# A change to a kernel

A Trainium2 kernel in raw Bass. Each change is traced through the code before it is run; then its result is given, and at the end why.

## The inputs

From the reference program:

~~~python
D_MODEL = 1024
BATCH = 1
SEQ = 256
DEPTH = 1
N_META = 16
BLOCK = 128
PREFIX = BLOCK
N_PAD = PREFIX - N_META
ATT_HEADS = 16
ATT_KV_HEADS = 2
ATT_GROUP = ATT_HEADS // ATT_KV_HEADS
ATT_HEAD_DIM = 64
WINDOW = 128
RET_HEADS = 4
RET_KEY_DIM = 128
RET_VALUE_DIM = 256
ATT_Q_W = ATT_HEADS * ATT_HEAD_DIM
ATT_KV_W = ATT_KV_HEADS * ATT_HEAD_DIM
RET_QK_W = RET_HEADS * RET_KEY_DIM
RET_V_W = RET_HEADS * RET_VALUE_DIM
GATE_W = 2 * D_MODEL
SPLIT_POINTS = (ATT_Q_W,
                ATT_Q_W + ATT_KV_W,
                ATT_Q_W + 2 * ATT_KV_W,
                ATT_Q_W + 2 * ATT_KV_W + RET_QK_W,
                ATT_Q_W + 2 * ATT_KV_W + 2 * RET_QK_W,
                ATT_Q_W + 2 * ATT_KV_W + 2 * RET_QK_W + RET_V_W,
                ATT_Q_W + 2 * ATT_KV_W + 2 * RET_QK_W + 2 * RET_V_W)
IN_WIDTH = ATT_Q_W + 2 * ATT_KV_W + 2 * RET_QK_W + 2 * RET_V_W + GATE_W
N_EXPERTS = 32
TOP_K = 4
D_FF = 1024
SWIGLU_ALPHA = 1.702
SWIGLU_LIMIT = 7.0
EPS = 1e-5
def setup_inputs(seed: int = 0) -> dict:
    key = jax.random.key(seed)
    ks = jax.random.split(key, 20)
    f32 = jnp.float32
    nrm = lambda k, s, sc: jax.random.normal(k, s, f32) * sc
    return {
        "x": nrm(ks[0], (BATCH, SEQ, D_MODEL), 1.0),
        "meta_tokens": nrm(ks[1], (N_META, D_MODEL), 1.0),
        "mix_norm_gain": 1.0 + nrm(ks[2], (DEPTH, D_MODEL), 0.02),
        "w_in": nrm(ks[3], (DEPTH, D_MODEL, IN_WIDTH), D_MODEL ** -0.5),
        "q_norm_gain": 1.0 + nrm(ks[4], (DEPTH, ATT_HEAD_DIM), 0.02),
        "k_norm_gain": 1.0 + nrm(ks[5], (DEPTH, ATT_HEAD_DIM), 0.02),
        "attn_sinks": nrm(ks[6], (DEPTH, ATT_HEADS), 0.5),
        "w_attn_branch": nrm(ks[7], (DEPTH, ATT_Q_W, D_MODEL), ATT_Q_W ** -0.5),
        "w_ret_branch": nrm(ks[8], (DEPTH, RET_V_W, D_MODEL), RET_V_W ** -0.5),
        "w_out": nrm(ks[9], (DEPTH, D_MODEL, D_MODEL), D_MODEL ** -0.5),
        "ffn_norm_gain": 1.0 + nrm(ks[10], (DEPTH, D_MODEL), 0.02),
        "w_router": nrm(ks[11], (DEPTH, D_MODEL, N_EXPERTS), D_MODEL ** -0.5),
        "b_router": nrm(ks[12], (DEPTH, N_EXPERTS), 0.01),
        "w_gate_up": nrm(ks[13], (DEPTH, N_EXPERTS, D_MODEL, 2 * D_FF), D_MODEL ** -0.5),
        "b_gate_up": nrm(ks[14], (DEPTH, N_EXPERTS, 2 * D_FF), 0.01),
        "w_down": nrm(ks[15], (DEPTH, N_EXPERTS, D_FF, D_MODEL), D_FF ** -0.5),
        "b_down": nrm(ks[16], (DEPTH, N_EXPERTS, D_MODEL), 0.01),
    }
def setup_inputs(seed=0):
    import zlib
    import numpy as np
    out = dict(_drawn_inputs(seed))
    spreads = {}
    factors = {'q_norm_gain': 6.981,
     'k_norm_gain': 4.021,
     'b_router': 3.115,
     'b_gate_up': 8.0,
     'b_down': 8.0}
    for name, (base, spread) in spreads.items():
        noise = np.random.default_rng([zlib.crc32(name.encode()), seed]).standard_normal(out[name].shape)
        drawn = base * np.exp(spread * noise) if base else spread * noise
        out[name] = __import__('jax').numpy.asarray(drawn.astype(out[name].dtype))
    for name, factor in factors.items():
        out[name] = (out[name] * factor).astype(out[name].dtype)
    return out
~~~

## The kernel

This version passes the check below. Parts that the changes do not touch are left out, as marked.

~~~python
from contextlib import ExitStack
import numpy as np
import concourse.bass as bass
from concourse import mybir
F32 = mybir.dt.float32
I32 = mybir.dt.int32
U32 = mybir.dt.uint32
ALU = mybir.AluOpType
ACT = mybir.ActivationFunctionType
AX = mybir.AxisListType
P = 128
D = 1024
KC = D // P
META, TOK = 16, 256
ALL = META + TOK
BLK = 128
HEADS, DH = 16, 64
PAIRS = HEADS // 2
RH, RDK, RDV = 4, 128, 256
EXPERTS, TOPK, FF = 32, 4, 1024
# ... lines 21 to 25 left out
UCOL = 256
CAP = 64
# ... lines 28 to 37 left out
P1, P6, P7, P5, P3, P4, P2 = range(7)
# ... lines 39 to 72 left out
STEPS, UNIT_OF, FREE_AFTER = step_table()
AT = {c: i for i, c in enumerate(STEPS)}
# ... lines 75 to 80 left out
    at = 0
# ... lines 82 to 90 left out
    at = 0
# ... lines 92 to 100 left out
        at, n = CONST_COLS[name]
# ... lines 102 to 130 left out
def build(nc, xT, mix_w, consts, params, b_down, w_gate_up, w_down, out):
    with ExitStack() as ctx:
# ... lines 133 to 143 left out
        def cut(reg, at, shape, parts=P):
# ... lines 145 to 151 left out
        x_sb = cut(region(KC * ALL), 0, (KC, ALL))
# ... lines 153 to 167 left out
        gate_sb, e_out = cut(r_gate, 0, (2, 2 * TOK)), cut(r_gate, 0, (D,))
# ... lines 169 to 191 left out
        meta_pair = cut(r_p, 2 * TOK, (2 * META,))
# ... lines 193 to 197 left out
        sel, selw, selwT = cut(r_p, 0, (2, 2 * CAP)), cut(r_p, 256, (2, 2 * CAP)), cut(r_p, 512, (TOK,))
# ... lines 199 to 215 left out
        q_norm, q_rho, q_slope = (cut(small, 32 * i, (2, PAIRS, 2)) for i in range(3))
        v_tok = region(2)
        gain_rows = region(KC)
# ... lines 219 to 242 left out
        def quarter(h, n=QUARTER):
            return slice(QUARTER * h, QUARTER * h + n)
# ... lines 245 to 249 left out
        gain_split, gain_by_half = (cut(r_rq, 16 * EXPERTS + KC * i, (2, KC // 2)) for i in range(2))
        slopes = const("slopes").rearrange("p (b j x) -> p b j x", b=2, x=2)
        ps = ctx.enter_context(nc.psum_tensor("ps", [P, 8, 512], F32))
        PROJ, SCORE, PT_META, PT, PV = 0, 2, 4, 5, 7
        COUNT, WT, LOGIT = 2, 6, 3
        GATE, UP, DOWN, ADD, Y = 0, 2, 4, 6, 4
        folded, folded_sq = ps[:, COUNT, TOK:TOK + 2 * EXPERTS], ps[:, PROJ, 0:2]
        totals = ps[:, UP + 1, TOK:TOK + EXPERTS]
        add_ps = ps[:, ADD:ADD + 2, :].rearrange("p b (c t) -> p b c t", t=TOK)
# ... lines 259 to 266 left out
        early_in, params_in, late_in, bdown_in = sem("early_in"), sem("params_in"), sem("late_in"), sem("bdown_in")
# ... lines 268 to 274 left out
        proj_done, proj_read = sem("proj_done"), sem("proj_read")
        k_sq, k_stat, k_root = sem("k_sq"), sem("k_stat"), sem("k_root")
        k_ready, v_turned, v_ready = sem("k_ready"), sem("v_turned"), sem("v_ready")
        q_sq, q_stat, q_root, q_ready = sem("q_sq"), sem("q_stat"), sem("q_root"), sem("q_ready")
# ... lines 279 to 293 left out
        rows_ready = sem("rows_ready")
# ... lines 295 to 303 left out
        bias_split, bias_in, added = sem("bias_split"), sem("bias_in"), sem("added")
# ... lines 305 to 310 left out
        summed, stored = sem("summed"), sem("stored")
# ... lines 312 to 320 left out
            return landed[u % NP], 16 * (u // NP + 1)
        def unit_weights(u):
            return unit_place(u).rearrange("p (k n) -> p k n", k=KC)
        u_norm = ring[:, 10].rearrange("p (k t) -> p k t", k=KC)
        w_sums = ring[:, 6:9].rearrange("p i (j k n) -> p i j k n", j=2, k=HALF)
        u_sums = ring[:, 9].rearrange("p (s k t) -> p s k t", s=4, k=HALF)
        y_sums = ring[:, 11].rearrange("p (s k t) -> p s k t", s=4, k=HALF)
        in_tmp, in_p, in_att, in_norm = r_tmp[:, 1024:], r_p[:, 7 * TOK:], r_att, ring[:, 10]
        def partial(n):
# ... lines 330 to 335 stand in the diff
            of, at = (ring[:, 11], VALUE_AT + i * ALL) if i < 7 else (tmp[:, 0], VALUE_AT)
            return of[:, at + first:at + first + n]
        def tile_operand(kind):
            of = u_norm if kind in ("rg", "ga", "gr") else attT
            return yT if kind == "wr" else of.rearrange("p k (b t) -> p k b t", b=2)
        def tile_sums(kind):
            return y_sums if kind in ("wa", "wr") else u_sums
        def tile_weights(n):
            u = UNIT_OF[TILES[n] + (0,)]
# ... lines 345 to 385 left out
        def _(sp):
            for h in range(2):
                sp.dma_start(x_sb[:, 4 * h:4 * h + 4], xT[:, 4 * h:4 * h + 4]).then_inc(x_in[h], 16)
# ... lines 389 to 417 left out
            def behind_values():
                sp.wait_ge(proj_done, AT[("rv", KC - 1)] + 1)
# ... lines 420 to 426 left out
            def behind_attention():
                sp.wait_ge(proj_read, AT[("wa", 1, P2)] + 1)
                first_unit(1)
            def behind_sums():
                sp.wait_ge(proj_done, AT[("gr", 1, P4)] + 1)
                first_unit(2)
            def first_units():
                sp.wait_ge(proj_done, AT[("wr", 1, P4)] + 1)
                first_unit(3)
                sp.wait_ge(proj_done, AT[("wr", 1, P2)] + 1)
# ... lines 437 to 471 left out
            def last_down_units(m, odd, lap, first_q, pieces):
                for n in range(4):
# ... lines 474 to 477 left out
                    if n == 3 and pieces == 2:
                        for jj in range(2):
                            part = slice(jj * D, (jj + 1) * D)
                            sp.dma_start(dst[:, :, part], src[:, :, part]).then_inc(tail_landed[jj], 16)
# ... lines 482 to 484 left out
            for u in range(1, NU):
                if u in early_units:
                    early_units[u]()
                if u == NP:
                    sp.wait_ge(bias_split, 1)
                    to = param("b_gate_up").rearrange("p (j n) -> p j n", j=4)
                    for a in range(4):
                        for j in range(4):
                            sp.dma_start(to[QUARTER * a:QUARTER * (a + 1), j], b_gu_by_row[j:P:4, a]).then_inc(bias_in, 16)
                    for a in range(2):
                        for j in range(2):
                            sp.dma_start(gain_by_half[64 * a:64 * (a + 1), j], gain_split[j:P:2, a]).then_inc(bias_in, 16)
# ... lines 497 to 503 left out
            over = sp.value_load(over_i[0:1, :], min_val=0, max_val=48)
            last_m = sp.compute_val(over + 14)
            with sp.Fori(2, last_m, 2) as m:
                lap_0 = sp.compute_val(m & 15)
                lap_1 = sp.compute_val((m + 1) & 15)
                lap_2 = sp.compute_val((m + 2) & 15)
                pair_units(m, 0, lap_1, lap_0)
                pair_units(m + 1, 1, lap_2, lap_1)
# ... lines 512 to 521 stand in the diff
            def project(c, halfway=None, features=range(KC), final=True):
                kind, i = STEPS[c]
                u = UNIT_OF[kind, i]
                if features[0] == 0:
                    if c == 0:
                        pe.wait_ge(first_landed, 16)
                    elif CHUNKS[2 * u] == (kind, i):
                        pe.wait_ge(*unit_landed(u))
                    if READ_AHEAD[c]:
                        pe.wait_ge(proj_read, READ_AHEAD[c])
                half = CHUNKS[2 * u:2 * u + 2].index((kind, i))
                w = unit_weights(u)
                for k in features:
# ... lines 535 to 540 left out
                    else:
                        rhs = u_sb[:, k, META:ALL]
                    columns = ALL if kind in ("k", "v", "rk", "rv") else TOK
                    last = mm(ps[:, PROJ + BANK[c], 0:columns], w[:, k, half * P:(half + 1) * P], rhs,
                              start=(k == 0), stop=(final and k == features[-1]), skip_group_check=True)
                return last
            def multiply(kind, t, g):
                c, n, u = AT[kind, t, g], TILES.index((kind, t)), UNIT_OF[kind, t, g]
# ... lines 549 to 551 left out
                if g == P1:
                    pe.wait_ge(*unit_landed(u))
                    if kind in ("rg", "ga", "gr"):
                        pe.wait_ge(u_normal, 1)
                    elif kind == "wa":
                        pe.wait_ge(att_read, PAIRS)
# ... lines 558 to 560 left out
                elif g == P6:
                    pe.wait_ge(x_summed, {"rg": 1, "ga": 1, "gr": 1, "wa": 2, "wr": 3}[kind])
# ... lines 563 to 576 left out
                pe.wait_ge(proj_read, READ_AHEAD[c])
                for k in range(HALF):
                    last = mm(ps[:, PROJ + BANK[c], 0:UCOL], left[:, k], right[:, k], start=(k == 0), stop=(k == HALF - 1),
# ... lines 580 to 590 left out
            def mix_stats():
                for k in range(KC):
                    if k == 4:
                        for _ in range(2):
                            mm(ps[:, PROJ + 1, 0:TOK], one_in[:, 0:P], one_in, start=True, stop=True)
# ... lines 596 to 598 left out
                    last = mm(ps[QUARTER * a:QUARTER * (a + 1), SCORE, 0:ALL], one_in[:, 0:QUARTER], xsq[:, k], start=(k < 4),
                              stop=(k >= 4), skip_group_check=True)
                last.then_inc(part_stat, 1)
            def mix_stats_folded():
                pe.wait_ge(part_copied, 1)
                mm(ps[:, SCORE, 0:ALL], one_in[:, 0:P], r_mix, start=True, stop=True).then_inc(mix_stat, 1)
                pe.wait_ge(landed[0], 16)
            def mix_roots_by_token():
                pe.wait_ge(mix_root, 1)
                pe.wait_ge(early_in, 16)
                for b in range(2):
                    last = mm(ps[:, PV, 32 + b:33 + b], root[0:1, META + b * BLK:META + (b + 1) * BLK],
                              ones[0:1, 0:1], start=True, stop=True)
                last.then_inc(mix_stat, 1)
            def q_stats(g):
# ... lines 614 to 617 left out
                for a in range(4):
                    last = mm(ps[quarter(a), PV, g * TOK:(g + 1) * TOK], con[:, at:at + QUARTER], q_squares[:, a],
# ... lines 620 to 629 left out
            def scores(j):
                if j == 0:
                    pe.wait_ge(proj_read, AT[("rq", 0)])
# ... lines 633 to 635 left out
                heads = (slice(0, DH), slice(DH, P))
                for x, f in enumerate(heads):
                    near = slice(BLK, ALL) if x == 0 else slice(0, B1K)
                    mm(ps[:, SCORE + x, 0:B1K], qT[f, j, 0:BLK], k_two[f, near], start=True, stop=True)
                for x, f in enumerate(heads):
                    last = mm(ps[:, SCORE + x, B1K:SCW], qT[f, j, BLK:TOK], k_two[f, :], start=True, stop=True)
                last.then_inc(scored, 1)
            def turn_probs(j):
# ... lines 644 to 648 left out
                keys = ((0, 2 * B1K + BLK, 2 * B1K), (B1K + META, 2 * B1K + B2K + META, 2 * B1K + B2K + B1K))
                for x in range(2):
                    for c, at in enumerate(keys[x]):
                        last = turn(ps[:, PT + x, c * BLK:(c + 1) * BLK], prob[:, j % 2, at:at + BLK], ident)
                last.then_inc(turned, 1)
            def attend(j):
                if j == 0:
                    pe.wait_ge(v_ready, 1)
                    pe.wait_ge(q_root, 2)
# ... lines 658 to 660 left out
                mm(ps[:, PV, 0:TOK], v_meta, probT_meta, start=True, stop=False, skip_group_check=True)
                heads = (slice(0, DH), slice(DH, P))
                for x, f in enumerate(heads):
                    mm(ps[f, PV, 0:TOK], v_kv[:, 0, f], probT[:, 3 * x:3 * x + 2], start=False, stop=False,
                       skip_group_check=True)
                for x, f in enumerate(heads):
                    last = mm(ps[f, PV, BLK:TOK], v_kv[:, 1, f], probT[:, 3 * x + 2], start=False, stop=True,
                              skip_group_check=True)
                last.then_inc(att_done, 1)
            def turn_value(i):
                bank = PT_META + i % 2
                if i == 0:
                    pe.wait_ge(zeros_set, 2)
                    pe.wait_ge(proj_read, AT[("rv", 2 * RH - 1)] + 1)
# ... lines 675 to 678 left out
                turn(ps[:, bank, 2 * P:3 * P], value_columns(i, META + BLK, BLK), ident).then_inc(rv_turned, 1)
            def ret_scores(h):
                if h == 0:
                    pe.wait_ge(score_read, PAIRS)
# ... lines 683 to 729 left out
            mm(ps[:, PT + 1, 0:ALL], const("heads2"), sq[:, 0, 0:ALL], start=True, stop=True).then_inc(k_stat, 1)
            pe.wait_ge(proj_read, AT[("v", 0)] + 1)
            turn(ps[0:QUARTER, PT_META, 0:P], meta_pair, ident)
            turn(ps[:, PT, 0:P], tmp[:, 1, META:META + BLK], ident)
            turn(ps[:, PT, P:2 * P], tmp[:, 1, META + BLK:ALL], ident).then_inc(v_turned, 1)
# ... lines 735 to 812 left out
            multiply("wr", 1, P6)
# ... lines 814 to 824 left out
            def route(g, n):
                pe.wait_ge(router_gained, 1)
                pe.wait_ge(proj_read, AT[("out", 4 * g + n - 1)] + 1)
                for i in range(n):
                    mm(ps[EXPERTS * i:EXPERTS * (i + 1), LOGIT, 0:TOK], w_rt[:, 4 * g + i], x_sb[:, 4 * g + i, META:ALL],
                       start=(g == 0), stop=(g == 1 or i == 3), skip_group_check=True)
                pe.wait_ge(h_sq, 4 * g + n)
                for i in range(n):
                    last = mm(ps[EXPERTS * i:EXPERTS * (i + 1), COUNT, 0:TOK], ones[:, 0:EXPERTS], hsq[:, i],
# ... lines 834 to 838 left out
            project(AT[("out", 0)], None, early, False)
            pe.wait_ge(merged_ready, 8)
            turn_merged(SCORE, (4, 5), (0,))
            project(AT[("out", 1)], None, early, False)
            pe.wait_ge(merged_copied, 5)
            for k in range(2):
                project(AT[("out", k)], None, late).then_inc(proj_done, 1)
            for k in range(2, KC):
                whole(AT[("out", k)], route_seventh if k == 7 else None)
                if k == 5:
                    route(0, 4).then_inc(routed, 1)
            def h_of(k, t):
                return x_sb[:, k, META + t * P:META + (t + 1) * P]
# ... lines 852 to 857 left out
            for t in range(2):
                mm(folded_sq[:, t:t + 1], part_sq[:, t * P:(t + 1) * P], fold[:, 0:1], start=(t == 0), stop=False,
                   skip_group_check=True)
            pe.wait_ge(logit_read, 1)
            for t in range(2):
                mm(folded[:, t * EXPERTS:(t + 1) * EXPERTS], part_logit[:, t * P:(t + 1) * P], fold, start=(t == 0),
                   stop=False, skip_group_check=True)
            pe.wait_ge(h_sq, KC)
            for t in range(2):
                last = mm(folded_sq[:, t:t + 1], hsq[:, 3, t * P:(t + 1) * P], ones[:, 0:1], start=False, stop=True,
                          skip_group_check=True)
            last.then_inc(h_folded, 1)
            pe.wait_ge(proj_read, NS)
            for t in range(2):
                last = mm(folded[:, t * EXPERTS:(t + 1) * EXPERTS], h_of(KC - 1, t), w_rt[:, KC - 1],
# ... lines 873 to 877 left out
            mm(ps[:, COUNT, 0:2 * EXPERTS], const("tri"), chosen.rearrange("p t e -> p (t e)"), start=True, stop=False,
               skip_group_check=True)
            mm(ps[:, COUNT, EXPERTS:2 * EXPERTS], ones, chosen[:, 0], start=False, stop=True,
               skip_group_check=True).then_inc(counted, 1)
            for t in range(2):
                last = mm(totals, ones, chosen[:, t], start=(t == 0), stop=(t == 1))
            last.then_inc(totalled, 1)
            def gather_rows(bank, k, at=None):
                bank, at = (bank + k // 4, k % 4) if at is None else (bank, at)
                for t in range(2):
                    last = mm(ps[:, bank, at * P:(at + 1) * P], u2tok[:, t, k * P:(k + 1) * P], sel[:, t],
# ... lines 889 to 896 left out
            halves = (slice(0, CAP), slice(CAP, 2 * CAP))
# ... lines 898 to 901 left out
            def gate_up_both(j, home, columns, bank=GATE, second_half=None, last_of_pair=False):
# ... lines 903 to 906 left out
                for b in range(4):
# ... lines 908 to 914 left out
                    for x, half in enumerate(halves):
                        at = x * 2048 + b * 512
                        rows = split_place(x, b * 512, b * 512 + 512) if home is None else w[:, at:at + 512]
                        last = mm(ps[half, bank + b], columns(j)[:, half], rows, start=(j == 0), stop=(j == 7))
# ... lines 919 to 921 left out
            def gate_up(i, where, columns, second_half):
                w = [landed_unit(where(2 * i + x)) for x in range(2)]
                for jj in range(2):
                    j = 2 * i + jj
                    for b in range(4):
# ... lines 927 to 929 left out
                        for x, half in enumerate(halves):
                            last = mm(ps[half, GATE + b], columns[:, j, half], w[x][:, at:at + 512],
# ... lines 932 to 934 left out
            def turn_hidden(n):
                pe.wait_ge(gates_copied, n + 1)
                pe.wait_ge(ups_copied, n + 1)
                for c in range(16):
                    last = turn(ps[:, GATE + c // 4, (c % 4) * P:(c % 4 + 1) * P], gu_raw[:, c], ident)
                last.then_inc(gu_turned, 1)
            def turn_weighted(m, before=None):
# ... lines 942 to 944 left out
                elif not isinstance(m, int):
                    pe.wait_ge(added, 4 * m - 5 if before is None else before)
                for t in range(2):
                    last = turn(ps[:, ADD, t * P:(t + 1) * P], selw[:, t], ident)
                last.then_inc(selw_turned, 1)
            def down_step(w, g, j, b, x):
                k = 4 * g + j
                return mm(ps[halves[x], DOWN + b], e_act[:, k, halves[x]], w[:, j * D + b * 512:j * D + (b + 1) * 512],
                          start=(k == 0), stop=(k == 7))
            def down(g, w):
                for b in range(2):
                    for j in range(4):
                        for x in range(2):
                            last = down_step(w[x], g, j, b, x)
                            if b == 1 and j == 3:
                                last.then_inc(dn_used, 1)
# ... lines 961 to 974 stand in the diff
                        for x in range(2):
                            k = 4 * g + 2 * i + jj
                            at = 2048 * x + 1024 * jj + 512 * b
                            last = mm(ps[halves[x], DOWN + b], e_act[:, k, halves[x]], w[:, at:at + 512],
                                      start=(k == 0), stop=(k == 7))
                    if b == 0 and k == 7:
                        last.then_inc(first_half, 1)
                if 1 in rows:
                    last.then_inc(dn_used, 1)
            def add_back(m):
# ... lines 985 to 987 left out
                for b in range(4):
                    if not (first_sum and b < 2):
                        pe.wait_ge(added, 4 * m + b - 5)
                    for c in range(2):
                        at = (2 * b + c) * P
                        if first_sum:
                            mm(add_ps[:, b % 2, c], b_dn[:, at:at + P], wgtT, start=True, stop=False)
                            mm(add_ps[:, b % 2, c], e_out_0[:, at:at + P], selwT_0, start=False, stop=False)
                        last = mm(add_ps[:, b % 2, c], e_out[:, at:at + P], selwT, start=not first_sum, stop=True)
                    last.then_inc(summed, 1)
            def gather_some(bank, chunks, arrived):
                for at, c in enumerate(chunks):
# ... lines 1000 to 1038 left out
            def pair(m, odd=None, last_pair=False):
# ... lines 1040 to 1070 left out
                if not last_pair:
                    pe.wait_ge(sel_ready, m + 3)
                    pe.wait_ge(gate_read, m + 2)
                    gather(GATE)
# ... lines 1075 to 1085 left out
            last_m = pe.compute_val(over + 14)
            with pe.Fori(2, last_m, 2) as m:
                pair(m, 0)
                pair(m + 1, 1)
            pair(last_m, 0, True)
            pe.wait_ge(act_ready, last_m + 2)
            pe.wait_ge(eout_ready, 2 * last_m + 2)
            for n in range(3):
                down_both(landed_unit(place(last_m + 1, n, 1)), n // 2, n % 2)
                if n == 1:
                    turn_weighted(last_m + 1, 4 * last_m - 4)
            w = place(last_m + 1, 3, 1)[0]
# ... lines 1098 to 1100 left out
            pe.wait_ge(selwT_ready, last_m + 2)
            add_back_last(last_m + 1, False)
        @block.scalar
        def _(act):
            A = nc.scalar.activation
            act.dma_start(par[:, 0:KC], params[:, 0:KC]).then_inc(gain_in, 16)
            for h in range(2):
                act.wait_ge(x_in[h], 16)
                A(xsq[:, 4 * h:4 * h + 4], x_sb[:, 4 * h:4 * h + 4], ACT.Square).then_inc(squared, 1)
# ... lines 1110 to 1118 left out
            act.wait_ge(proj_read, 1)
            A(sq[:, 0, 0:ALL], tmp[:, 0, 0:ALL], ACT.Square).then_inc(k_sq, 1)
            def query(j):
                c = AT[("q", j)]
# ... lines 1123 to 1128 left out
                act.wait_ge(proj_read, c)
                A(qT[:, j], ps[:, PROJ + BANK[c], 0:TOK], ACT.Copy, scale=param("q_gain")).then_inc(proj_read, 1)
            act.dma_start(con[:, N_CONST_EARLY:N_CONST], consts[:, N_CONST_EARLY:N_CONST]).then_inc(late_in, 16)
# ... lines 1132 to 1150 left out
            for b in range(2):
                A(q_norm[:, b].rearrange("p (g a) x -> p g a x", g=2),
                  ps[:, PT_META].rearrange("p (g b a x) -> p b g a x", g=2, b=2, a=4)[:, b, :, :, 0:2], ACT.Sqrt,
                  bias=v_tok[:, b:b + 1]).then_inc(q_root, 1)
# ... lines 1155 to 1174 left out
            def first_product(kind, t):
                c = AT[kind, t, P1]
                act.wait_ge(proj_done, c + 1)
                act.wait_ge(proj_read, c)
                A(partial(TILES.index((kind, t)))[:, 0], ps[:, PROJ + BANK[c], 0:UCOL], ACT.Copy).then_inc(proj_read, 1)
            def gate(kind, t):
                act.wait_ge(proj_read, AT[kind, t, P2] + 1)
# ... lines 1182 to 1192 left out
            act.wait_ge(proj_read, AT[("rg", 1, P2)] + 1)
# ... lines 1194 to 1236 left out
            for k in range(KC):
# ... lines 1238 to 1242 left out
                act.wait_ge(proj_read, AT[("out", k)] + 1)
                A(hsq[:, k % 4], x_sb[:, k, META:ALL], ACT.Square).then_inc(h_sq, 1)
# ... lines 1245 to 1259 left out
            def raw_gate(n, bank=GATE):
# ... lines 1261 to 1269 left out
            def down_read(m):
                to = e_out_0 if isinstance(m, int) else e_out
# ... lines 1272 to 1275 left out
            def weights_read(m):
                to = selwT_0 if isinstance(m, int) else selwT
                act.wait_ge(selw_turned, m + 1)
                A(to, ps[:, ADD, 0:TOK], ACT.Copy).then_inc(selwT_ready, 1)
            act.wait_ge(pairs_ready, 1)
            over = act.value_load(over_i[0:1, :], min_val=0, max_val=48)
            last_m = act.compute_val(over + 14)
# ... lines 1283 to 1289 left out
            with act.Fori(1, last_m) as m:
# ... lines 1291 to 1294 left out
            raw_gate(last_m + 1)
            gate_sigmoid(last_m + 1)
            weights_read(last_m)
            down_read(last_m)
            weights_read(last_m + 1)
            down_read(last_m + 1)
        @block.vector
        def _(dve):
            V = nc.vector
            steps = [0]
            def link(ins):
                steps[0] += 1
                ins.then_inc(vec_step, 1)
                dve.wait_ge(vec_step, steps[0])
            dve.wait_ge(gain_in, 16)
            for h in range(2):
                dve.wait_ge(x_in[h], 16)
                for k in range(4 * h, 4 * h + 4):
                    last = V.tensor_scalar(u_sb[:, k], x_sb[:, k], param("mix_gain")[:, k:k + 1], None, ALU.mult)
                last.then_inc(gained, 1)
            dve.wait_ge(mix_root, 1)
            V.reciprocal(r_mix, root).then_inc(mix_r, 1)
            dve.wait_ge(mix_r, 1)
            def evict(c, dst):
                n = dst.shape[-1]
                dve.wait_ge(proj_done, c + 1)
                V.tensor_tensor(dst, ps[:, PROJ + BANK[c], 0:n], r_mix[:, ALL - n:ALL], ALU.mult).then_inc(proj_read, 1)
            evict(0, tmp[:, 0, 0:ALL])
            dve.wait_ge(proj_done, 2)
            dve.wait_ge(zeros_set, 1)
            for x, f in enumerate((slice(0, DH), slice(DH, P))):
                V.tensor_tensor(meta_pair[f, x * META:(x + 1) * META], ps[f, PROJ + 1, 0:META], r_mix[f, 0:META], ALU.mult)
            evict(1, tmp[:, 1, 0:ALL])
            dve.wait_ge(k_root, 1)
            dve.wait_ge(proj_read, 2)
            link(V.reciprocal(root, root))
            dve.wait_ge(params_in, 16)
            for to, part, f in ((0, slice(B1K, ALL), slice(0, DH)), (BLK, slice(META, B1K), slice(0, DH)),
                                (2 * BLK, slice(0, META), slice(0, DH)), (0, slice(0, ALL), slice(DH, P))):
                n = part.stop - part.start
                last = V.scalar_tensor_tensor(k_two[f, to:to + n], tmp[f, 0, part], param("k_gain")[f], root[f, part],
                                              ALU.mult, ALU.mult)
            last.then_inc(k_ready, 1)
            V.tensor_tensor(w_rt, w_rt, param("ffn_gain").rearrange("p (k o) -> p k o", o=1).to_broadcast([P, KC, EXPERTS]),
                            ALU.mult).then_inc(router_gained, 1)
            def sums_of(x, to):
                a11, a12, a21, a22 = x[:, 0:HALF, 0], x[:, HALF:KC, 0], x[:, 0:HALF, 1], x[:, HALF:KC, 1]
                link(V.tensor_tensor(to[:, 0], a21, a22, ALU.add))
                link(V.tensor_tensor(to[:, 1], to[:, 0], a11, ALU.subtract))
                V.tensor_tensor(to[:, 2], a11, a21, ALU.subtract)
                V.tensor_tensor(to[:, 3], a12, to[:, 1], ALU.subtract).then_inc(x_summed, 1)
            V.tensor_tensor(u_norm, u_sb[:, :, META:ALL],
                            r_mix[:, META:ALL].rearrange("p (o t) -> p o t", o=1).to_broadcast([P, KC, TOK]),
                            ALU.mult).then_inc(u_normal, 1)
            dve.wait_ge(u_normal, 1)
            sums_of(tile_operand("ga"), u_sums)
            def sum_weights(n, part):
                b11, b12, b21, b22 = tile_weights(n)
                t1, t2_t4, t3 = weight_sums(n)
                if part == 0:
                    u = UNIT_OF[TILES[n] + (P1,)]
                    dve.wait_ge(*unit_landed(u))
                    dve.wait_ge(*unit_landed(u + 1))
                    if n >= 3:
                        dve.wait_ge(proj_done, AT[TILES[n - 3] + (P2,)] + 1)
                    V.tensor_tensor(t1, b12, b11, ALU.subtract).then_inc(w_summed, 1)
                elif part == 1:
                    dve.wait_ge(w_summed, 3 * n + 1)
                    V.tensor_tensor(t2_t4, b22, t1, ALU.subtract).then_inc(w_summed, 1)
                else:
                    V.tensor_tensor(t3, b22, b12, ALU.subtract).then_inc(w_summed, 1)
            def last_sum(n):
                dve.wait_ge(proj_done, AT[TILES[n] + (P6,)] + 1)
                t2_t4 = weight_sums(n)[1]
                V.tensor_tensor(t2_t4, tile_weights(n)[2], t2_t4, ALU.subtract).then_inc(last_summed, 1)
            def place_of(c):
                kind, i = STEPS[c]
                return {"rq": rqT, "rk": rkT}[kind][:, i] if kind != "rv" else value_chunk(i)
            def bias_scores(i):
                dve.wait_ge(scored, i + 1)
                for x in range(2):
                    for b, (lo, hi) in enumerate(((0, B1K), (B1K, SCW))):
                        at = ALIBI_AT[b][x]
                        last = V.scalar_tensor_tensor(prob_of(i, b)[:, x], const("alibi")[:, at:at + hi - lo],
                                                      q_slope[:, b, i, x:x + 1], ps[:, SCORE + x, lo:hi],
                                                      ALU.mult, ALU.add)
                last.then_inc(score_read, 1)
                dve.wait_ge(score_read, i + 1)
                V.tensor_reduce(s_max[:, 0], prob_of(i, 0), AX.X, ALU.max)
                link(V.tensor_reduce(s_max[:, 1], prob_of(i, 1), AX.X, ALU.max))
                link(V.tensor_tensor(s_max, s_max, q_rho[:, :, i], ALU.mult))
                sink = sinks[:, i:i + 1].to_broadcast([P, 2, 2])
                link(V.tensor_tensor(s_max, s_max, sink, ALU.max))
                if i >= 1:
                    dve.wait_ge(exped, i)
                V.tensor_scalar(s_neg, s_max, -1.0, None, ALU.mult)
                V.tensor_tensor(s_sink, sink, s_max, ALU.subtract).then_inc(biased, 1)
            def normalise(i):
                dve.wait_ge(exped, i + 1)
                link(V.tensor_tensor(s_den, s_sum, s_esink, ALU.add))
                link(V.reciprocal(s_rec, s_den))
                for x in range(2):
                    for b in range(2):
# ... lines 1398 to 1422 stand in the diff
            def combine(kind, t, g):
                c, n = AT[kind, t, g], TILES.index((kind, t))
                one, two, three, four = (partial(n)[:, i] for i in range(4))
                part = (rg_tok if kind == "rg" else merged_tok)[:, :, t * 2 * UCOL:(t + 1) * 2 * UCOL]
                to = gate_sb if kind in ("ga", "gr") else gated(n) if kind == "wr" else part
                b = ps[:, PROJ + BANK[c], 0:UCOL]
                dve.wait_ge(proj_read, c)
                dve.wait_ge(proj_done, c + 1)
                if g == P1:
                    last = V.tensor_copy(one, b)
                elif g == P6:
                    last = V.tensor_tensor(two, one, b, ALU.add)
                elif g == P7:
                    last = V.tensor_tensor(three, two, b, ALU.add)
                elif g == P5:
                    V.tensor_tensor(quadrant(to, g), three, b, ALU.add)
                    last = V.tensor_tensor(four, two, b, ALU.add)
                else:
                    last = V.tensor_tensor(quadrant(to, g), {P3: four, P4: three, P2: one}[g], b, ALU.add)
                last.then_inc(proj_read, 1)
                if g in (P5, P3, P4, P2) and kind in ("wa", "wr"):
                    dve.wait_ge(gate_sig, t + 1 if kind == "wa" else t + 3)
                    dve.wait_ge(proj_read, c + 1)
                    q = quadrant(to, g)
                    link(V.tensor_tensor(q, q, quadrant(gate_sb, g), ALU.mult))
# ... lines 1448 to 1453 stand in the diff
                dve.wait_ge(rscored, h + 1)
                V.tensor_tensor(rs[:, h, 0:TOK], ps[:, SCORE, 0:TOK], decay[:, h], ALU.mult)
                V.tensor_tensor(rs[:, h, TOK:TOK + BLK], ps[:, SCORE, TOK:TOK + BLK], decay[:, h, 0:BLK],
                                ALU.mult).then_inc(rscore_read, 1)
                if h == 0:
                    dve.wait_ge(meta_scored, 1)
                    V.tensor_tensor(rs_meta, ps[:, SCORE + 1, 0:TOK], decay_meta, ALU.mult).then_inc(meta_read, 1)
            def gate_retention(h):
                dve.wait_ge(sig_done, h + 1)
                f = slice(h * RDV, (h + 1) * RDV)
                V.tensor_tensor(rg_tok[:, :, f], rg_tok[:, :, f], sig_rg[:, :, f], ALU.mult).then_inc(rg_gated, 1)
            def ret_out(h):
                bank = (SCORE, SCORE + 1, PT + 1, PV)[h]
                dve.wait_ge(rg_gated, h + 1)
                for b in range(2):
                    g = rg_tok[:, b, h * RDV:(h + 1) * RDV]
# ... lines 1470 to 1477 stand in the diff
            combine("rg", 0, P5)
            combine("rg", 0, P3)
            sum_weights(1, 1)
            combine("rg", 0, P4)
            sum_weights(1, 2)
            combine("rg", 0, P2)
            combine("rg", 1, P1)
            read_ret_scores(0)
            combine("rg", 1, P6)
            last_sum(1)
            combine("rg", 1, P7)
            read_ret_scores(1)
            sum_weights(2, 0)
            combine("rg", 1, P5)
            combine("rg", 1, P3)
            read_ret_scores(2)
            sum_weights(2, 1)
            combine("rg", 1, P4)
            read_ret_scores(3)
            sum_weights(2, 2)
            combine("rg", 1, P2)
            combine("ga", 0, P1)
            combine("ga", 0, P6)
            last_sum(2)
            combine("ga", 0, P7)
            dve.wait_ge(att_read, PAIRS)
            dve.wait_ge(rv_turned, 2 * RH - 1)
            sums_of(tile_operand("wa"), y_sums)
            combine("ga", 0, P5)
            sum_weights(3, 0)
            combine("ga", 0, P3)
            sum_weights(3, 1)
            combine("ga", 0, P4)
            sum_weights(3, 2)
            gate_retention(0)
            combine("ga", 0, P2)
            for h in range(1, RH):
                gate_retention(h)
            for n in range(3, 10):
# ... lines 1517 to 1520 left out
                combine(kind, t, P6)
                last_sum(n)
                combine(kind, t, P7)
                if n == 4:
                    dve.wait_ge(ret_root, 1)
                    link(V.reciprocal(ret_recs, ret_roots))
                    ret_out(0)
                if n < 9:
                    sum_weights(n + 1, 0)
                combine(kind, t, P5)
                if n == 4:
                    ret_out(1)
                combine(kind, t, P3)
                if n == 6:
                    dve.wait_ge(proj_done, AT[("wa", 1, P3)] + 1)
                    dve.wait_ge(y_copied, RH)
                    sums_of(yT, y_sums)
                if n < 9:
                    sum_weights(n + 1, 1)
                combine(kind, t, P4)
                if n < 9:
                    sum_weights(n + 1, 2)
                combine(kind, t, P2)
            def merge(c):
# ... lines 1545 to 1547 left out
                h = x_sb[:, i, META:ALL]
                V.tensor_tensor(h, h, b, ALU.add).then_inc(proj_read, 1)
            for c in range(AT[("out", 0)], NS):
                if c == AT[("out", KC - 1)]:
# ... lines 1552 to 1555 left out
            V.reciprocal(r_tok, root_tok).then_inc(h_r, 1)
            dve.wait_ge(h_r, 1)
            dve.wait_ge(logit_folded, 1)
            for t in range(2):
                last = V.scalar_tensor_tensor(logits[:, t], folded[:, t * EXPERTS:(t + 1) * EXPERTS], r_tok[:, t:t + 1],
                                              param("b_router"), ALU.mult, ALU.add)
            link(last)
            for t in range(2):
                last = V.max(top8[:, t], logits[:, t])
            link(last)
            dve.wait_ge(lowest_set, 1)
            link(V.tensor_copy(best[:, :, 0:TOPK], top8[:, :, 0:TOPK]))
            for t in range(2):
                last = V.match_replace(marked[:, t], best[:, t], padded[:, t], -LOWEST)
            link(last)
            V.tensor_tensor(chosen, marked[:, :, 0:EXPERTS], logits, ALU.not_equal).then_inc(chosen_ready, 1)
            V.tensor_scalar(neg_top, top8[:, :, 0], -1.0, None, ALU.mult).then_inc(top_ready, 1)
# ... lines 1573 to 1575 left out
            link(V.scalar_tensor_tensor(posm, pos, 1.0, chosen, ALU.add, ALU.mult))
# ... lines 1577 to 1583 left out
            def weigh(m, lap, rnd):
# ... lines 1585 to 1592 left out
                V.tensor_tensor(over, over, w.rearrange("p t (x o) -> p t x o", o=1).to_broadcast([P, 2, 2, CAP]),
                                ALU.mult).then_inc(selw_ready, 1)
            def gained_columns(to, of, first):
                n = to.shape[1]
                return V.tensor_tensor(to, of.rearrange("p (c s) -> p c s", s=2 * CAP),
                                       gain_rows[:, first:first + n].rearrange("p (c o) -> p c o", o=1).to_broadcast([P, n, 2 * CAP]),
                                       ALU.mult)
# ... lines 1600 to 1604 left out
            def hidden(n, lap, raw=GATE):
                def link(ins, k):
                    ins.then_inc(vec_step, 1)
                    dve.wait_ge(vec_step, 2 * n + step0 + k)
                def biased(out, bank, half, sem_read, sem_value):
                    for b in range(2):
                        bias = b_gu[:, 2 * half + b, bass.ds(2 * lap, 2)].rearrange("p x (k s) -> p k x s", s=1)
                        last = V.tensor_tensor(out[:, 4 * b:4 * b + 4].rearrange("p k (x s) -> p k x s", x=2),
                                               ps[:, bank + b].rearrange("p (k x s) -> p k x s", k=4, x=2),
                                               bias.to_broadcast([P, 4, 2, CAP]), ALU.add)
# ... lines 1615 to 1618 left out
                              ps[:, raw + 2:raw + 4].rearrange("p g (f j) -> p g j f", j=4)).then_inc(ups_copied, 1)
                dve.wait_ge(gu_turned, n + 1)
                biased(e_gate, GATE, 0, gate_read, n + 1)
                V.tensor_scalar(e_gate, e_gate, LIMIT, None, ALU.min).then_inc(gate_ready, 1)
                biased(e_up, UP, 1, up_biased, n + 1)
                link(V.tensor_scalar(e_up, e_up, LIMIT, -LIMIT, ALU.min, ALU.max), 1)
                link(V.scalar_tensor_tensor(e_up, e_up, 1.0, e_gate, ALU.add, ALU.mult), 2)
                dve.wait_ge(sig_ready, n + 1)
                if not (isinstance(n, int) and n == 0):
# ... lines 1628 to 1638 stand in the diff
                    select((m + 2) & 15, ((m + 2) >> 4) & 3)
                hidden(m + 1, (m + 1) & 15)
                if not last_pair:
                    columns_read(m + 2, xeT, GATE)
                    add_up(4 * m - 4)
            select(0, 0)
            for i, chunks in enumerate(((0, 1), (1, 2), (2, 4))):
                dve.wait_ge(half_gathered, i + 1)
# ... lines 1647 to 1652 left out
            link(V.tensor_tensor(wgt, wgt, chosen, ALU.mult))
            link(V.tensor_reduce(wsum, wgt, AX.X, ALU.add))
            link(V.reciprocal(wrec, wsum))
            V.tensor_scalar(wgt[:, 0], wgt[:, 0], wrec[:, 0:1], None, ALU.mult)
            V.tensor_scalar(wgt[:, 1], wgt[:, 1], wrec[:, 1:2], None, ALU.mult).then_inc(wgt_ready, 1)
            dve.wait_ge(max_read, 1)
            link(V.tensor_scalar(n_over, n_max, float(CAP), 16.0, ALU.is_gt, ALU.mult))
            for r in (2, 3):
                link(V.tensor_scalar(n_tmp, n_max, float(r * CAP), 16.0, ALU.is_gt, ALU.mult))
                link(V.tensor_tensor(n_over, n_over, n_tmp, ALU.add))
# ... lines 1663 to 1668 left out
            last_m = dve.compute_val(over + 14)
# ... lines 1670 to 1675 left out
            V.tensor_scalar(xeT_1_last, ps[:, DOWN + 3, 3 * P:4 * P], gain_rows[:, 7:8], None, ALU.mult).then_inc(xe_ready, 1)
# ... lines 1677 to 1680 left out
            columns_read(2, xeT, GATE)
            with dve.Fori(1, last_m) as m:
                pair(m, False)
            pair(last_m, True)
            dve.wait_ge(selw_turned, last_m + 1)
            weigh(last_m + 1, 15, ((last_m + 1) >> 4) & 3)
            add_up(4 * last_m - 4, True)
def _chunk_columns():
    q, kv, rq, rv = HEADS * DH, 2 * DH, RH * RDK, RH * RDV
    base = {"q": 0, "k": q, "v": q + kv, "rq": q + 2 * kv}
    base["rk"] = base["rq"] + rq
    base["rv"] = base["rk"] + rq
    base["rg"] = base["rv"] + rv
    base["ga"] = base["rg"] + rv
    base["gr"] = base["ga"] + D
    a = np.arange(DH)
    def columns(kind, i):
        if kind == "q":
            return np.concatenate([i * DH + a, (i + PAIRS) * DH + a])
        return base[kind] + i * P + np.arange(P)
    return columns
def kernel(**inputs):
# ... lines 1703 to 1709 left out
    rows = np.concatenate([np.concatenate([j * DH + np.arange(DH), (j + PAIRS) * DH + np.arange(DH)])
                           for j in range(PAIRS)])
    full = {"wa": a["w_attn_branch"][0][rows], "wr": a["w_ret_branch"][0], "out": a["w_out"][0]}
    mix_w = np.empty((NU, P, KC, UCOL), np.float32)
    for c, (kind, i) in enumerate(CHUNKS):
# ... lines 1715 to 1719 left out
    params = np.concatenate([
        by_feature(a["mix_norm_gain"][0]), by_feature(a["ffn_norm_gain"][0]),
        np.tile(a["q_norm_gain"][0], 2)[:, None], np.tile(a["k_norm_gain"][0], 2)[:, None],
        np.broadcast_to(a["attn_sinks"][0].reshape(2, PAIRS).T.reshape(1, HEADS), (P, HEADS)),
# ... lines 1724 to 1738 left out
~~~

## The check

Each version is built for the chip and then run in the instruction-level simulator with its race detector on. The run must end, and the outputs must be finite and agree with the reference within bounds. A version can fail by a data race, a semaphore race, a deadlock, NaN or inf, wrong values, a read of memory that it has not written, or a refusal by the build. The simulator fills memory that was never written with NaN and refuses most reads of bytes that still belong to an earlier tile.

## Change 1, to the kernel above

~~~diff
--- before.py
+++ after.py
@@ -330,6 +330,8 @@
             return cut((in_tmp, in_tmp, in_tmp, in_p, in_p, in_p, in_att, in_att, in_att, in_norm)[n], 0, (4, TOK))
         def gated(n):
             return cut({7: in_att, 9: in_norm}[n], 1024, (2, 2 * TOK))
+        def last_sum_of(b, c):
+            return ps[:, ADD + 1, 0:TOK] if (b, c) == (3, 1) else ps[:, GATE + b, c * TOK:(c + 1) * TOK]
         def value_chunk(i):
             return ring[:, 11, VALUE_AT + i * ALL:VALUE_AT + (i + 1) * ALL] if i < 7 else tmp[:, 0, VALUE_AT:VALUE_AT + ALL]
         def value_columns(i, first, n):
@@ -512,10 +514,10 @@
             last_gate_up_units(last_m)
             last_down_units(last_m, 0, 14, 8, 1)
             last_down_units(last_m + 1, 1, 15, 0, 2)
-            for b in range(4):
-                sp.wait_ge(added, 4 * last_m - 3 + b)
-                sp.dma_start(out[:, 2 * b:2 * b + 2], x_sb[:, 2 * b:2 * b + 2, META:ALL]).then_inc(stored, 16)
-            sp.wait_ge(stored, 64)
+            for i, part in enumerate((slice(0, 2), slice(2, 4), slice(4, 6), slice(6, 7), slice(7, 8))):
+                sp.wait_ge(added, 4 * last_m - 3 + i)
+                sp.dma_start(out[:, part], x_sb[:, part, META:ALL]).then_inc(stored, 16)
+            sp.wait_ge(stored, 80)
         @block.tensor
         def _(pe):
             mm, turn = nc.tensor.matmul, nc.tensor.transpose
@@ -961,14 +963,16 @@
                     if g == 1 and b == 0:
                         last.then_inc(first_half, 1)
             def add_back_last(m, first):
+                if first:
+                    pe.wait_ge(added, 4 * m - 4)
                 for b in range(4):
                     pe.wait_ge(eout_ready, 2 * m + 1 + b // 2)
                     for c in range(2):
                         at = (2 * b + c) * P
-                        last = mm(ps[:, GATE + b, c * TOK:(c + 1) * TOK], e_out[:, at:at + P], selwT, start=first and c == 0,
+                        last = mm(last_sum_of(b, c), e_out[:, at:at + P], selwT, start=first and (c == 0 or b == 3),
                                   stop=not first, skip_group_check=True)
-                    if not first:
-                        last.then_inc(summed, 1)
+                        if not first and (c == 1 or b == 3):
+                            last.then_inc(summed, 1)
             def down_both(w, g, i, rows=(0, 1)):
                 for b in range(2):
                     for jj in rows:
@@ -1398,25 +1402,6 @@
                         v = prob_of(i, b)[:, x]
                         last = V.tensor_scalar(v, v, s_rec[:, b, x:x + 1], None, ALU.mult)
                 last.then_inc(prob_ready, 1)
-            evict_first = AT[("rq", 0)]
-            dve.wait_ge(proj_read, evict_first)
-            dve.wait_ge(bias_in, 16 * 20)
-            V.tensor_copy(gain_rows.rearrange("p (i j) -> p j i", j=2), gain_by_half).then_inc(rows_ready, 1)
-            dve.wait_ge(rows_ready, 1)
-            for i in range(PAIRS):
-                c = AT[("rq", 0)] + 2 * i
-                evict(c, place_of(c))
-                if i == 0:
-                    dve.wait_ge(q_root, 2)
-                    V.reciprocal(q_rho, q_norm).then_inc(q_ready, 1)
-                    dve.wait_ge(q_ready, 1)
-                    dve.wait_ge(late_in, 16)
-                    link(V.tensor_tensor(q_slope, q_norm, slopes, ALU.mult))
-                bias_scores(i)
-                evict(c + 1, place_of(c + 1))
-                normalise(i)
-                if i in (4, 5, 6):
-                    sum_weights(0, i - 4)
             def quadrant(of, g):
                 b, lo = {P5: (1, UCOL), P3: (0, UCOL), P4: (1, 0), P2: (0, 0)}[g]
                 return of[:, b, lo:lo + UCOL]
@@ -1448,6 +1433,28 @@
                     if kind == "wr":
                         m = quadrant(part, g)
                         V.tensor_tensor(m, m, q, ALU.add).then_inc(merged_ready, 1)
+            evict_first = AT[("rq", 0)]
+            dve.wait_ge(proj_read, evict_first)
+            dve.wait_ge(bias_in, 16 * 20)
+            V.tensor_copy(gain_rows.rearrange("p (i j) -> p j i", j=2), gain_by_half).then_inc(rows_ready, 1)
+            dve.wait_ge(rows_ready, 1)
+            for i in range(PAIRS):
+                c = AT[("rq", 0)] + 2 * i
+                evict(c, place_of(c))
+                if i == 0:
+                    dve.wait_ge(q_root, 2)
+                    V.reciprocal(q_rho, q_norm).then_inc(q_ready, 1)
+                    dve.wait_ge(q_ready, 1)
+                    dve.wait_ge(late_in, 16)
+                    link(V.tensor_tensor(q_slope, q_norm, slopes, ALU.mult))
+                bias_scores(i)
+                evict(c + 1, place_of(c + 1))
+                if i == PAIRS - 1:
+                    combine("rg", 0, P1)
+                    combine("rg", 0, P6)
+                normalise(i)
+                if i in (4, 5, 6):
+                    sum_weights(0, i - 4)
             def read_ret_scores(h):
                 if h == 0:
                     dve.wait_ge(att_done, PAIRS)
@@ -1470,8 +1477,6 @@
                     last = V.scalar_tensor_tensor(g, ps[:, bank, b * RDV:(b + 1) * RDV], ret_recs[:, h, b:b + 1], g,
                                                   ALU.mult, ALU.mult)
                 last.then_inc(ret_ready, 1)
-            combine("rg", 0, P1)
-            combine("rg", 0, P6)
             last_sum(0)
             combine("rg", 0, P7)
             sum_weights(1, 0)
@@ -1628,11 +1633,15 @@
                     dve.wait_ge(dn_used, 4 * n)
                 V.tensor_tensor(e_act, e_up, e_sig, ALU.mult).then_inc(act_ready, 1)
             def add_up(groups, last=False):
-                for b in range(4):
+                for b in range(3 if last else 4):
                     dve.wait_ge(summed, groups + b + 1)
                     h = x_sb[:, 2 * b:2 * b + 2, META:ALL]
                     y = ps[:, GATE + b].rearrange("p (c t) -> p c t", c=2) if last else add_ps[:, b % 2]
                     V.tensor_tensor(h, h, y, ALU.add).then_inc(added, 1)
+                for c in range(2 if last else 0):
+                    dve.wait_ge(summed, groups + 4 + c)
+                    h = x_sb[:, 6 + c, META:ALL]
+                    V.tensor_tensor(h, h, last_sum_of(3, c), ALU.add).then_inc(added, 1)
             def pair(m, last_pair):
                 weigh(m, m & 15, (m >> 4) & 3)
                 if not last_pair:
~~~

### Trace

1. The hunks, in order.
- H1: new `last_sum_of(b, c)`: bank ADD+1 = 7, columns 0:256 for (3, 1), else bank GATE+b.
- H2: SP stores in five parts; waits on `added`, final wait `stored` 80.
- H3: `add_back_last` gains a wait on `added`, writes through `last_sum_of`, new `start` rule, five `summed` increments.
- H4 and H5: the DVE attention loop moves below `def combine`; `combine("rg", 0, P1)` and `P6` enter trip i = 7, ahead of `normalise(7)`. Touches `proj_read`, `proj_done`, `prob_ready`, `partial(0)`.
- H6: those two calls leave their old place.
- H7: the last `add_up` does three double chunks, then chunks 6 and 7 alone; `summed`, `added`.

2. Counting `added` and `summed`, with `over` = 0, so L = `last_m` = 14.
DVE `pair(m, False)` runs m = 1..13, each with `add_up(4 * m - 4)`: four increments. After m = 1, `added` = 4; after m = 7, 28; after m = 13, 52 = 4L-4. `pair(last_m, True)` adds none.
`add_up(4m-4)` waits `summed` 4m-3..4m, which `add_back(m)` gives; its wait `added >= 4m+b-5` is 1 for m = 1, b = 2, the first reuse of bank 6. So `summed` is also 52 before the tail.
New tail on PE, `first` False: increments at (0,1), (1,1), (2,1), (3,0), (3,1): 53..57. DVE `add_up(52, True)` waits 53, 54, 55 for b = 0..2, then `groups + 4 + c` = 56, 57. Each wait names the matmul that ends the region read.
`added` goes 53..57; SP waits `4*14 - 3 + i` = 53..57 for chunks 0:2, 2:4, 4:6, 6:7, 7:8, in the order DVE adds them. Five DMAs at 16 give 80, and only the full count is awaited. All three counts agree.

3. The new wait `pe.wait_ge(added, 4 * m - 4)`. The call with `first` True is left out. Its `eout_ready` waits are 2m+1 and 2m+2, and the printed second call uses m = L+1 (31, 32) after `eout_ready >= 2L+2` = 30, so the first call fits m = L. The value is then 52. Can 52 be reached without PE passing this point? DVE reaches it in `pair(13, False)`, which needs `summed` 52 from `add_back(13)`. The printed `turn_weighted(last_m + 1, 4 * last_m - 4)` already waits for 52, but later. Where `add_back(13)` stands against the first call is left out. `add_back(13)` reads `e_out` and `selwT` of pair 13, and the first call reads the same names holding pair 14, so `add_back(13)` comes earlier on PE. The wait can be met.

4. Bank 7, earlier users. `add_ps[:, b % 2]` with b = 1, 3 is bank 7; its last read is b = 3 of `add_up(48)`, which increments `added` to 52. The wait of step 3 orders the new write after that read. Does another user hold bank 7 in the tail? `down_step` uses `DOWN + b` with b in 0..1: banks 4, 5. `gate_up` uses 0..3. `turn_weighted` writes bank ADD = 6 and ACT reads `ps[:, ADD, 0:TOK]`, bank 6 again. `xeT_1_last` reads `ps[:, DOWN + 3]` = bank 7 on DVE before the Fori loop, so before any `add_up`. `raw_gate(last_m + 1)` and `hidden` use default bank GATE. Bank 7 is free between `added` = 52 and the final read.

5. Accumulation flags. First call: `start=first and (c == 0 or b == 3)`. The Trainium skill, page "PSUM — Partial Sum Buffer", states that a starting matmul clears the written bits of its whole bank, and that a later one overwrites where the bit is clear and adds where it is set.
- b = 0..2: c = 0 starts, c = 1 overwrites its clear columns 256:512. Both halves then have bits set.
- (3,0): starts in bank 3, columns 0:256.
- (3,1): starts in bank 7, clearing the bits `add_back` left; without this start it would add onto pair 13's sum.
Second call: `start` is False throughout, each adds on set bits. Between the calls the printed PE work is `down_both` (banks 4, 5) and the transposes into bank 6; none clears banks 0..3 or 7. The sums are pair 14 plus pair 15.

6. Bank collisions in the tail. DVE reads bank 3 after `summed` 56 while PE may still write (3,1). That matmul now targets bank 7, so the banks differ. The same page says matmuls complete in program order, so 56 also covers the earlier writes. DVE reads bank 7 only after 57, the last matmul. Shapes: `h = x_sb[:, 6 + c, META:ALL]` is [128, 256], `last_sum_of(3, c)` is [128, 256]; one PSUM input, fp32. Output columns at = 768 and 896 match chunks 6 and 7. The store of chunk 6 reads bytes the add of chunk 7 does not touch.

7. The moved loop. Only definitions stand between its old and new place, so no wait is lost. The real change is the DVE order: evict(c+1), combine P1, combine P6, `normalise(7)`, then `last_sum(0)`. With c = rq0 + 14, c+1 is the 16th of 4 rq + 4 rk + 8 rv steps, which is ("rv", 7). `combine` P1 waits `proj_read >= c'` and `proj_done >= c'+1`; its `proj_read` increments keep their order, since `normalise` increments none.

8. Deadlock question: does PE need `prob_ready` 8 before it finishes ("rg", 0, P1) and P6? `turn_probs(7)` depends on `normalise(7)`. If PE issued it before those two multiplies, DVE would wait on `proj_done` while PE waits on `prob_ready`. The PE sequence is in lines 735 to 812, left out, and so are the waits of `turn_probs`. The printed waits of `multiply`: P1 needs the unit, `u_normal` 1, `proj_read`; P6 needs `x_summed` 1 and possibly `w_summed`, given by `sum_weights(0, 0..2)` in trips 4, 5, 6, all before trip 7. None of these depends on `normalise(7)`. The printed lines show no cycle; the order itself stays open.

9. Data question: `partial(0)` is `r_tmp[:, 1024:]`; `one` and `two` take its first 512 columns. They are now written before `normalise(7)`. That function touches `s_den`, `s_rec` and `prob_of(7, b)`; ACT's exp of trip 7 may also still run, as `exped >= 8` is now awaited later. Where `prob` is cut is left out. `probT` may lie in that region too. The old place also came before `att_done` = 8, with only `normalise(7)` between, so PE readers of trip 7 were no better ordered by DVE waits. The lost order is `exped >= 8`, which matters if `prob` or `probT` shares `in_tmp`. `one` is written under that name by the P1 copy and read by P6 after `dve.wait_ge(proj_read, c)`, which the copy increments. PSUM banks are PROJ 0/1, guarded by `proj_done`.

10. Weighing. The tail counts close at 57, 57 and 80, the flags are right, and no bank is shared by two engines unordered. Two possibilities rest on lines left out: first a PE order that puts `turn_probs(7)` before the rg multiplies (a hang on every schedule, if so), then an overlap of `prob` with `in_tmp`. No printed line shows either. The riskiest new printed access is the write to bank 7, closed by `pe.wait_ge(added, 4 * m - 4)`. The version is expected to pass.

Verdict before the run: it passes the check (chance of passing: 66 in 100).

### Result

The version passed the check.

## Why change 1 passed

A near version failed with a data race:

~~~text
PsumBankConflict: PSUM bank conflict (core 0): DVE READ(ps) and the earlier PE WRITE(ps) both use PSUM bank 3, partitions 0-31, and nothing orders them: the earlier instruction is PE instruction #3070 and engine DVE is only synchronized with PE instructions through #3069.
Prior Instruction I-2779 :  PE Matmult out=[dt.float32@ps_set+1792:[[4096, 128], [1, 256]]] in=[dt.float32@arena_set+15168:[[28576, 128], [1, 256]], dt.float32@arena_set+9344:[[28576, 128], [1, 128]]] start_tensor_calc=False stop_tensor_calc=True tile_size=(128, 128) tile_position=(0, 0)  update:S[summed]++1
[cut]
~~~

From that version to this one:

~~~diff
--- before.py
+++ after.py
@@ -331,4 +331,6 @@
         def gated(n):
             return cut({7: in_att, 9: in_norm}[n], 1024, (2, 2 * TOK))
+        def last_sum_of(b, c):
+            return ps[:, ADD + 1, 0:TOK] if (b, c) == (3, 1) else ps[:, GATE + b, c * TOK:(c + 1) * TOK]
         def value_chunk(i):
             return ring[:, 11, VALUE_AT + i * ALL:VALUE_AT + (i + 1) * ALL] if i < 7 else tmp[:, 0, VALUE_AT:VALUE_AT + ALL]
@@ -962,9 +964,11 @@
                         last.then_inc(first_half, 1)
             def add_back_last(m, first):
+                if first:
+                    pe.wait_ge(added, 4 * m - 4)
                 for b in range(4):
                     pe.wait_ge(eout_ready, 2 * m + 1 + b // 2)
                     for c in range(2):
                         at = (2 * b + c) * P
-                        last = mm(ps[:, GATE + b, c * TOK:(c + 1) * TOK], e_out[:, at:at + P], selwT, start=first and c == 0,
+                        last = mm(last_sum_of(b, c), e_out[:, at:at + P], selwT, start=first and (c == 0 or b == 3),
                                   stop=not first, skip_group_check=True)
                         if not first and (c == 1 or b == 3):
@@ -1638,5 +1642,5 @@
                     dve.wait_ge(summed, groups + 4 + c)
                     h = x_sb[:, 6 + c, META:ALL]
-                    V.tensor_tensor(h, h, ps[:, GATE + 3, c * TOK:(c + 1) * TOK], ALU.add).then_inc(added, 1)
+                    V.tensor_tensor(h, h, last_sum_of(3, c), ALU.add).then_inc(added, 1)
             def pair(m, last_pair):
                 weigh(m, m & 15, (m >> 4) & 3)
~~~

The riskiest place is the split of the last chunk pair. With `last_m` = 14, the last `add_up` lets DVE read chunk 6 once `summed` reaches 56. That increment comes from the (3, 0) matmul, and the (3, 1) matmul that gives 57 may still be running.

The near version kept both halves in `ps[:, GATE + 3, c * TOK:(c + 1) * TOK]`. The message names a DVE read and a PE write in bank 3, with DVE synchronized through #3069 and the write at #3070, `I-2779`. Its offset 1792 is 3 × 512 + 256, the columns of (3, 1). The reader is likely the c = 0 add of chunk 6.

The deciding rule is in the message and in the Trainium skill, page "PSUM — Partial Sum Buffer": two engines must not use one bank and quadrant at once, even on disjoint columns. The two agree. `last_sum_of` moves (3, 1) to bank `ADD + 1` = 7, which DVE next reads only at 57.

Two more lines guard bank 7. `pe.wait_ge(added, 4 * m - 4)` orders the write after the loop's last read of that bank. `b == 3` in `start` makes (3, 1) overwrite whatever the written bits hold. By the page's rule the bits of its columns 0:256 are already clear, because the c = 1 matmul of `add_back` also starts and so clears the whole bank before it sets columns 256:512. Versions with (3, 1) in bank 7 but without either line are not run.

On a chip. No chip run of this version is shown, and a pass in the simulator leaves that open.

The trace in hindsight. Step 6 decided it: at `summed` 56 the pending (3, 1) matmul targets bank 7, not the bank 3 being read. Step 4 closed the risk of bank 7's earlier reader. Step 5 has the right flags, but one remark in it is false: without the start, (3, 1) would not add onto pair 13's sum, since the starting c = 1 matmul of `add_back` leaves the bits of columns 0:256 clear and the write would overwrite there.

Step 3 inferred m = L for the left-out first call. Step 4 took the banks of `raw_gate` from its default, with the body left out. Steps 8 and 9 rested on the left-out PE order and the left-out place of `prob`. The pass settles both for the simulator: no hang over `prob_ready` and no race on `partial(0)`.

To carry over. When a semaphore increment is moved earlier so that a reader takes part of a PSUM result sooner, check that no matmul still to come writes the same bank and quadrant, even on other columns, unless it is ordered after that read. For a region moved to another bank, check its last earlier reader and its `start` flag.
